# A change to a kernel

A Trainium2 kernel in Tile for eight cores. Each change is traced through the code before it is run; then its result is given, and at the end why.

## The inputs

From the reference program:

~~~python
D_MODEL = 2048
BATCH = 1
SEQ = 256
DEPTH = 2
PLE_DIM = 256
N_MIXERS = 2
RET_HEADS = 8
RET_QK_DIM = D_MODEL // RET_HEADS
RET_V_DIM = 2 * D_MODEL // RET_HEADS
RET_PROJ = 2 * RET_HEADS * RET_QK_DIM + 2 * RET_HEADS * RET_V_DIM
RET_CHUNK = 128
ROPE_BASE = 10000.0
POOL_WIDTH = 2 * D_MODEL
POOL_WINDOWS = (2, 4, 8, 16)
POOL_GROUPS = len(POOL_WINDOWS)
POOL_GROUP_DIM = POOL_WIDTH // POOL_GROUPS
N_RET_LAYERS = (DEPTH + 1) // 2
N_POOL_LAYERS = DEPTH // 2
NORM_EPS = 1e-6
GN_EPS = 1e-5
kernel_name = "retnet_pool_interleaved_hybrid"
_drawn_inputs = setup_float32
def setup_float32(seed: int = 0) -> dict:
    key = jax.random.key(0)
    ks = jax.random.split(key, 16)
    nrm = jax.random.normal
    f32 = jnp.float32
    x = nrm(ks[0], (BATCH, SEQ, D_MODEL), f32)
    p = nrm(ks[1], (DEPTH, BATCH, SEQ, PLE_DIM), f32)
    ret_norm = 1.0 + 0.02 * nrm(ks[2], (N_RET_LAYERS, D_MODEL), f32)
    ret_w_in = nrm(ks[3], (N_RET_LAYERS, D_MODEL, RET_PROJ), f32) * D_MODEL ** -0.5
    ret_w_out = nrm(ks[4], (N_RET_LAYERS, RET_HEADS * RET_V_DIM, D_MODEL), f32) * (RET_HEADS * RET_V_DIM) ** -0.5
    pool_norm = 1.0 + 0.02 * nrm(ks[5], (N_POOL_LAYERS, D_MODEL), f32)
    pool_w_in = nrm(ks[6], (N_POOL_LAYERS, D_MODEL, 2 * POOL_WIDTH), f32) * D_MODEL ** -0.5
    pool_w_group = nrm(ks[7], (N_POOL_LAYERS, POOL_GROUPS, POOL_GROUP_DIM, POOL_GROUP_DIM), f32) * POOL_GROUP_DIM ** -0.5
    pool_scale = 1.0 + 0.1 * nrm(ks[8], (N_POOL_LAYERS, POOL_WIDTH), f32)
    pool_w_out = nrm(ks[9], (N_POOL_LAYERS, POOL_WIDTH, D_MODEL), f32) * POOL_WIDTH ** -0.5
    ple_norm = 1.0 + 0.02 * nrm(ks[10], (DEPTH, D_MODEL), f32)
    ple_w_gate = nrm(ks[11], (DEPTH, D_MODEL, D_MODEL), f32) * D_MODEL ** -0.5
    ple_w_proj = nrm(ks[12], (DEPTH, PLE_DIM, D_MODEL), f32) * PLE_DIM ** -0.5
    final_norm = 1.0 + 0.02 * nrm(ks[13], (D_MODEL,), f32)
    return {"x": x, "p": p, "ret_norm": ret_norm, "ret_w_in": ret_w_in, "ret_w_out": ret_w_out,
            "pool_norm": pool_norm, "pool_w_in": pool_w_in, "pool_w_group": pool_w_group,
            "pool_scale": pool_scale, "pool_w_out": pool_w_out, "ple_norm": ple_norm,
            "ple_w_gate": ple_w_gate, "ple_w_proj": ple_w_proj, "final_norm": final_norm}
def setup_float32(seed=0):
    import zlib
    import numpy as np
    out = dict(_drawn_inputs(seed))
    spreads = {}
    factors = {'ret_norm': 2.847, 'pool_norm': 5.36, 'ple_norm': 50.847, 'final_norm': 7.686}
    for name, (base, spread) in spreads.items():
        noise = np.random.default_rng([zlib.crc32(name.encode()), seed]).standard_normal(out[name].shape)
        drawn = base * np.exp(spread * noise) if base else spread * noise
        out[name] = __import__('jax').numpy.asarray(drawn.astype(out[name].dtype))
    for name, factor in factors.items():
        out[name] = (out[name] * factor).astype(out[name].dtype)
    return out
def setup_inputs():
    return {k: jnp.asarray(v).astype(jnp.bfloat16) for k, v in setup_float32(0).items()}
~~~

## The kernel

This version passes the check below.

~~~python
import numpy as np
import ml_dtypes
import concourse.bass as bass
import concourse.tile as tile
from concourse import mybir
from concourse.libnrt import ArmIdentity
from concourse.replica_groups import get_dma_mask_from_physical
BF = mybir.dt.bfloat16
F32 = mybir.dt.float32
ALU = mybir.AluOpType
ACTF = mybir.ActivationFunctionType
P = 128
D = 2048
S = 256
DK = 256
DV = 512
HEADS = 8
NEPS = 1e-6
GEPS = 1e-5
WINDOWS = (2, 4, 8, 16)
DEPTH = 4
ALL8 = ("core_a", "core_b", "hbm")
GROUPS = [list(range(8))]
ARMS = [ArmIdentity(i, n=128) for i in range(128)]
LOG = {a.logical: i for i, a in enumerate(ARMS)}
PAS = {a.logical: a.pa for a in ARMS}
def input_shard_spec():
    return {
        "ret_w_out": (None, None, ALL8),
        "pool_norm": (None, ALL8),
        "pool_w_group": (None, ("core_a", "core_b"), None, "hbm"),
        "pool_scale": (None, ALL8),
        "pool_w_out": (None, None, ALL8),
        "ple_norm": (None, ALL8),
        "ple_w_gate": (None, None, ALL8),
        "ple_w_proj": (None, None, ALL8),
        "final_norm": (ALL8,),
    }
def _rope_tables():
    freq = 10000.0 ** (-np.linspace(0.0, 1.0, DK // 2, dtype=np.float32))
    ang = freq.astype(np.float32)[:, None] * np.arange(S, dtype=np.float32)[None, :]
    cs = np.stack([np.cos(ang.astype(np.float64)), np.sin(ang.astype(np.float64))], axis=1)
    return np.ascontiguousarray(cs.astype(ml_dtypes.bfloat16))
def _decay_tables():
    h = np.arange(HEADS, dtype=np.float64)
    lg = np.log1p(-(2.0 ** (-5.0 - h)))
    j = np.arange(P)[:, None]
    i = np.arange(P)[None, :]
    d0 = (i - j).astype(np.float64)
    diag = np.where(d0 >= 0, np.exp(np.maximum(d0, 0)[None] * lg[:, None, None]), 0.0)
    off = np.exp((d0 + P)[None] * lg[:, None, None])
    t = np.stack([diag, off], axis=2) * DK ** -0.5
    return np.ascontiguousarray(t.astype(ml_dtypes.bfloat16))
def _pool_tables():
    out = np.zeros((4, P, 3, P), np.float64)
    s = np.arange(P)[:, None]
    t = np.arange(P)[None, :]
    for g, w in enumerate(WINDOWS):
        inside = (s <= t) & (s > t - w)
        eye = np.eye(P)
        out[g, :, 0] = inside / np.minimum(t + 1, w) - eye
        out[g, :, 1] = inside / w - eye
        out[g, :, 2] = (s > t + P - w) / w
    return np.ascontiguousarray(out.astype(ml_dtypes.bfloat16))
class Stream:
    def __init__(self):
        self.now = 0.0
        self.jobs = []
        self.n = 0
    def later(self, delay, fn):
        self.n += 1
        self.jobs.append((self.now + delay, self.n, fn))
        self.jobs.sort()
    def step(self, ns):
        self.now += ns
        while self.jobs and self.jobs[0][0] <= self.now:
            self.jobs.pop(0)[2]()
    def flush(self):
        while self.jobs:
            t, _, fn = self.jobs.pop(0)
            self.now = max(self.now, t)
            fn()
def kernel(tc, ins, outs):
    nc = tc.nc
    out = outs[0]
    rope_c = nc.inline_tensor(_rope_tables(), name="rope_c")
    decay_c = nc.inline_tensor(_decay_tables(), name="decay_c")
    pool_c = nc.inline_tensor(_pool_tables(), name="pool_c")
    ET = mybir.EngineType
    with (
        tc.sbuf_pool(name="sb", bufs=1) as sb,
        tc.psum_pool(name="ps", bufs=1) as ps,
        tc.manual_schedule(engines={ET.PE, ET.SP, ET.Activation, ET.DVE, ET.Pool}),
    ):
        def T(shape, dt=BF, name=None, tag=None, bufs=1):
            return sb.tile(shape, dt, name=name, tag=tag or name, bufs=bufs)
        mmn = [0]
        def mmps(shape):
            mmn[0] += 1
            return ps.tile(shape, F32, name=f"mm{mmn[0]}", tag="mm", bufs=5)
        def tpps(shape):
            mmn[0] += 1
            return ps.tile(shape, BF, name=f"tp{mmn[0]}", tag="tp", bufs=3)
        st = Stream()
        def mm(o, l, r, start, stop):
            nc.tensor.matmul(o, l, r, start=start, stop=stop)
            st.step(r.free_size() / 1.95 if hasattr(r, "free_size") else 130)
        zr = [[T([P, 8, 256], name=f"zr{h}{e}") for e in range(2)] for h in range(2)]
        hr = [[[T([P, 8, 65], F32, name=f"hr{x}{h}{c}") for c in range(2)] for h in range(2)] for x in range(2)]
        hr += hr
        z2r = zr
        dr = [T([P, 512], name=f"dr{h}") for h in range(2)]
        shared = [t[:] for a in zr for t in a]
        shared += [t[:] for x in hr[:2] for a in x for t in a] + [t[:] for t in dr]
        flight = []
        waiting = []
        SYNC = mybir.DependencyInfo(mybir.DependencyClass.Sync, mybir.DependencyReason.DATA)
        def hold(event):
            waiting.append([event, None])
        def event(name, inst):
            for w in waiting:
                if w[0] == name:
                    tc.add_manual_dep(w[1].ins, inst.ins.name, SYNC, reason="exchange first")
        def ld(o, i, gated=True, eng=None):
            ins_ = (eng or nc.sync).dma_start(out=o, in_=i)
            if gated and len(flight) >= DEPTH:
                tc.add_manual_dep(ins_.ins, flight[-DEPTH].ins.name, SYNC, reason="queue depth")
            for w in waiting:
                if w[1] is None:
                    w[1] = ins_
            if gated is not None:
                flight.append(ins_)
        xx = T([P, 2, 4096], name="xx")
        xs = xx[:, 0, :].rearrange("p (h d) -> p h d", h=2)
        xT = xx[:, 1, :].rearrange("p (j s) -> p j s", s=S)
        xv = ins["x"][0].rearrange("(h p) d -> p h d", p=P)
        wz = T([P, 512], name="wz")
        nc.vector.memset(wz[:], 0.0)
        onesq = T([P, P], name="onesq")
        nc.vector.memset(onesq[:], 1.0)
        mhalf = T([P, 1], F32, name="mhalf")
        nc.vector.memset(mhalf[:], -0.5)
        ident = T([P, P], name="ident")
        nc.gpsimd.affine_select(out=ident[:], in_=onesq[:], pattern=[[-1, P]], compare_op=ALU.is_equal,
                                fill=0.0, base=0, channel_multiplier=1)
        def ldx(c0, c1):
            ld(xs[:, :, c0 * 128:c1 * 128], xv[:, :, c0 * 128:c1 * 128], False)
        ldx(0, 4)
        gst = T([16, P], name="gst")
        ld(gst[:], ins["ret_norm"][0].rearrange("(j p) -> j p", p=P), False)
        ldx(4, 8)
        pid = nc.sync.partition_id()
        hb = pid % 2
        grp = pid // 2
        pidp = nc.gpsimd.partition_id()
        pida = nc.scalar.partition_id()
        wq = T([P, 16, 256], name="wq")
        wk = T([P, 16, 256], name="wk")
        wv = T([P, 16, 512], name="wv")
        wg = T([P, 16, 512], name="wg")
        win = ins["ret_w_in"][0].rearrange("(j p) c -> p j c", p=P)
        def ldqk(j0, j1, eng, me, gated):
            js = slice(j0, j1)
            ld(wq[:, js, :], win[:, js, bass.ds(me * 256, 256)], gated, eng)
            ld(wk[:, js, :], win[:, js, bass.ds(me * 256 + 2048, 256)], gated, eng)
        ldqk(0, 2, nc.scalar, pida, False)
        ldqk(2, 4, nc.scalar, pida, False)
        for j0, j1 in ((4, 6), (6, 8), (8, 12), (12, 16)):
            if j0 >= 8:
                ldx(j0, j1)
            ldqk(j0, j1, nc.sync, pid, False)
        rope = T([P, 2, S], name="rope")
        ld(rope[:], rope_c[:, :, :])
        gst2 = T([10, P], name="gst2")
        fgr = T([1, 256], name="fgr")
        small = [(gst2[0:2, :], ins["pool_norm"][0].rearrange("(j p) -> j p", p=P)),
                 (gst2[2:6, :], ins["ple_norm"].rearrange("i (j p) -> (i j) p", p=P)),
                 (gst2[6:10, :], ins["pool_scale"][0].rearrange("(j p) -> j p", p=P)),
                 (fgr[:], ins["final_norm"][:].rearrange("(o c) -> o c", o=1))]
        def ld512(w, src, off, n=16):
            for q in range(n // 2):
                js = slice(q * 2, q * 2 + 2)
                ld(w[:, js, :], src[:, js, bass.ds(off, 512)])
                if q >= 2 and small:
                    ld(*small.pop(0), None)
        def ldwo(w, src, ev):
            sv = src.rearrange("(r e i p) c -> e i p r c", e=2, i=2, p=P)
            for e in range(2):
                for i in range(2):
                    for q in range(2):
                        if (e, i, q) in ev:
                            hold(ev[e, i, q])
                        ld(w[:, e, i * 8 + q * 4:i * 8 + q * 4 + 4, :], sv[e, i, :, q * 4:q * 4 + 4])
        def ldgt(w, src, k):
            sv = src.rearrange("(r k p) c -> k p r c", k=2, p=P)
            for q in range(2):
                ld(w[:, k, q * 4:q * 4 + 4, :], sv[k, :, q * 4:q * 4 + 4, :])
        ld512(wv, win, pid * 512 + 4096)
        decay = T([P, 2, P], name="decay")
        ld(decay[:], decay_c[:, :, :, :][bass.ds(pid, 1)].rearrange("o p t i -> p (o t) i"))
        ld512(wg, win, pid * 512 + 8192)
        wo = T([P, 2, 16, 256], name="wo")
        ldwo(wo, ins["ret_w_out"][0], {(1, 1, 0): "z00"})
        xo = T([P, 2, 256], name="xo")
        nc.gpsimd.tensor_copy(xo[:], xs[:, :, bass.ds(pidp * 256, 256)])
        wgt = [T([P, 2, 8, 256], name="wgt0"), None]
        pl = T([P, 2, 2, 256], name="pl")
        wpr = T([P, 2, 2, 256], name="wpr")
        def ldpl(i):
            ld(pl[:, i], ins["p"][i, 0].rearrange("(h p) c -> p h c", p=P), None)
            ld(wpr[:, i], ins["ple_w_proj"][i].rearrange("(j p) c -> p j c", p=P), None)
        hold("z01")
        ldgt(wgt[0], ins["ple_w_gate"][0], 0)
        ldpl(0)
        hold("z11")
        ldgt(wgt[0], ins["ple_w_gate"][0], 1)
        poolm = T([P, 3, P], name="poolm")
        wpu = wpg = wgr = wo2 = None
        with tc.collective(replica_groups=GROUPS, shared_outs=shared, sems=20) as cc:
            semi = [0]
            joint = {}
            def bcast(dst, src, pair=None):
                if pair in joint:
                    sem, inc0, dst0 = joint.pop(pair)
                else:
                    sem, inc0, dst0 = cc.sems[semi[0]], 0, []
                    semi[0] += 1
                inc = cc.remote_dma_broadcast_einops(dst, src, remote_sem=sem, repeat="R p f -> S p R f")
                if pair is not None and not dst0:
                    joint[pair] = (sem, inc, [dst])
                else:
                    cc.wait_inc(sem, inc0 + inc, acquire=dst0 + [dst])
            def pairx(dst, src):
                sem = cc.sems[semi[0]]
                semi[0] += 1
                for arm in tc.SwitchCoreId([mybir.EngineType.Pool], n=128):
                    to = PAS[arm.logical ^ 1]
                    mask = get_dma_mask_from_physical(LOG[arm.logical], LOG[arm.logical ^ 1])
                    cc.remote_dma(dst, src, remote_sem=sem, pid=to.pnc, routing_id=to.rid, dma_engine_mask=mask)
                cc.wait_inc(sem, bin(mask).count("1"), acquire=[dst])
            def rms(ss, name):
                r = T([P, 1], F32, name=name)
                nc.gpsimd.tensor_tensor(r[:], ss, mhalf[:], ALU.pow)
                return r
            wps = mmps([P, 512])
            for i in range(6):
                mm(wps[:], wz[:, 0:128], wz[:], True, True)
            gain = T([P, 32], F32, name="gain")
            gps = tpps([P, 16])
            nc.tensor.transpose(gps[:], gst[:], ident[0:16, 0:16])
            nc.vector.tensor_copy(gain[:, 0:16], gps[:])
            g_pool = [gain[:, 16 + c:17 + c] for c in range(2)]
            g_ple = [[gain[:, 18 + 2 * i + c:19 + 2 * i + c] for c in range(2)] for i in range(2)]
            fgn = T([P, 256], F32, name="fgn")
            def late_gains():
                gp2 = tpps([P, 10])
                nc.tensor.transpose(gp2[:], gst2[:], ident[0:10, 0:10])
                nc.vector.tensor_copy(gain[:, 16:26], gp2[:])
                fps = mmps([P, 256])
                nc.tensor.matmul(fps[:], onesq[0:1, :], fgr[:], start=True, stop=True)
                nc.scalar.copy(fgn[:], fps[:])
            def xtrans(q):
                tp = tpps([P, 2, S])
                for jj in range(2):
                    j = q * 2 + jj
                    for h in range(2):
                        nc.tensor.transpose(tp[:, jj, h * 128:(h + 1) * 128], xs[:, h, j * 128:(j + 1) * 128], ident[:])
                for jj in range(2):
                    j = q * 2 + jj
                    if q % 2 == 0:
                        nc.vector.tensor_scalar(xT[:, j, :], tp[:, jj, :], gain[:, j:j + 1], None, ALU.mult)
                    else:
                        nc.scalar.activation(xT[:, j, :], tp[:, jj, :], ACTF.Copy, scale=gain[:, j:j + 1])
            qps = mmps([P, 2, S])
            kps = mmps([P, 2, S])
            def qk(q):
                for j in range(q * 2, q * 2 + 2):
                    for w, pt in ((wq, qps), (wk, kps)):
                        wt = w[:, j, :].rearrange("p (m t) -> p t m", t=2)
                        for e in range(2):
                            nc.tensor.matmul(pt[:, e, :], wt[:, e, :], xT[:, j, :], start=(j == 0 and e == 0), stop=(j == 15 and e == 1), skip_group_check=True)
                            st.step(131)
            junk = T([P, 512], name="junk")
            ssx = [T([P, 4], F32, name=f"ssx{h}") for h in range(2)]
            def squares(q):
                for h in range(2):
                    nc.scalar.activation(junk[:], xs[:, h, q * 512:(q + 1) * 512], ACTF.Square, scale=D ** -0.5, accum_out=ssx[h][:, q:q + 1])
            xtrans(0)
            xtrans(1)
            for q in range(8):
                qk(q)
                if q < 6:
                    xtrans(q + 2)
                if q in (1, 3, 5, 7):
                    squares(q // 2)
            rot = []
            for nm, pt in (("q", qps), ("k", kps)):
                a = T([P, 2, S], F32, name="rota", tag="t2k", bufs=3)
                b = T([P, 2, S], F32, name="rotb", tag="t2k", bufs=3)
                o = T([P, 2, S], name=f"rot{nm}")
                nc.vector.tensor_tensor(a[:], pt[:], rope[:, 0:1, :].to_broadcast([P, 2, S]), ALU.mult)
                nc.vector.tensor_tensor(b[:], pt[:], rope[:, 1:2, :].to_broadcast([P, 2, S]), ALU.mult)
                nc.vector.tensor_tensor(o[:, 0, :], a[:, 0, :], b[:, 1, :], ALU.subtract)
                nc.vector.tensor_tensor(o[:, 1, :], a[:, 1, :], b[:, 0, :], ALU.add)
                rot.append(o)
            qr, kr = rot
            rx = []
            for h in range(2):
                s1 = T([P, 1], F32, name=f"s1x{h}")
                jx = T([P, 2], F32, name=f"jx{h}")
                nc.vector.scalar_tensor_tensor(jx[:], ssx[h][:, 0:2], NEPS / 2, ssx[h][:, 2:4], ALU.add, ALU.add, accum_out=s1[:])
                rx.append(rms(s1[:], f"rx{h}"))
            vt = []
            def vproj():
                pv = [mmps([P, 512]) for h in range(2)]
                for j in range(16):
                    for h in range(2):
                        mm(pv[h][:], xT[:, j, h * 128:(h + 1) * 128], wv[:, j, :], j == 0, j == 15)
                for h in range(2):
                    v = T([P, 512], name=f"v{h}")
                    nc.scalar.activation(v[:], pv[h][:], ACTF.Copy, scale=rx[h][:])
                    vt.append(v)
            sct = {}
            def scores(h):
                p = mmps([P, h + 1, P])
                for jb in range(h + 1):
                    for e in range(2):
                        mm(p[:, jb, :], kr[:, e, jb * 128:(jb + 1) * 128], qr[:, e, h * 128:(h + 1) * 128], e == 0, e == 1)
                for jb in range(h + 1):
                    t = T([P, P], name=f"sc{h}{jb}")
                    nc.vector.scalar_tensor_tensor(t[:], p[:, jb, :], rx[jb][:], decay[:, h - jb, :], ALU.mult, ALU.mult)
                    sct[h, jb] = t
            yn = {}
            norms = {}
            powers = {}
            def yproj(h):
                p = mmps([P, 512])
                for jb in range(h + 1):
                    mm(p[:], sct[h, jb][:], vt[jb][:], jb == 0, jb == h)
                stt = T([P, 6], F32, name=f"bst{h}")
                nc.vector.bn_stats(stt[:], p[:])
                mv = T([P, 2], F32, name=f"mv{h}")
                nc.vector.bn_aggr(mv[:], stt[:])
                r2 = T([P, 1], F32, name=f"r2{h}")
                nc.vector.tensor_tensor(r2[:], rx[h][:], rx[h][:], ALU.mult)
                vv = T([P, 1], F32, name=f"vv{h}")
                nc.vector.tensor_scalar(vv[:], mv[:, 1:2], r2[:], GEPS, ALU.mult, ALU.add)
                powers[h] = lambda: nc.gpsimd.tensor_tensor(vv[:], vv[:], mhalf[:], ALU.pow)
                if h == 0:
                    powers[h]()
                y = T([P, 512], name=f"yn{h}")
                yn[h] = y
                def norm(e):
                    es = slice(e * 256, e * 256 + 256)
                    if e == 0:
                        nc.vector.tensor_tensor(vv[:], vv[:], rx[h][:], ALU.mult)
                    nc.vector.tensor_scalar(y[:, es], p[:, es], mv[:, 0:1], vv[:], ALU.subtract, ALU.mult)
                norms[h] = norm
            zt = {}
            def gsilu(h, e, p, r, dst):
                es = slice(e * 256, e * 256 + 256)
                sg = T([P, 256], F32, name="sg", tag="t2k", bufs=3)
                nc.scalar.activation(sg[:], p[:], ACTF.Sigmoid, scale=r[:])
                nc.vector.scalar_tensor_tensor(dst[:, es], p[:], r[:], sg[:], ALU.mult, ALU.mult)
            def sendz(src, e, dst, nm, col=None):
                zp = T([P, 256], name=nm)
                tp = tpps([P, 256])
                for i in range(2):
                    nc.tensor.transpose(tp[:, i * 128:(i + 1) * 128], src[:, (2 * e + i) * 128:(2 * e + i + 1) * 128], ident[:])
                for i in range(2) if col is not None else range(1):
                    cs = slice(i * 128, i * 128 + 128) if col is not None else slice(0, 256)
                    sc_ = gain[:, col + 2 * e + i:col + 2 * e + i + 1] if col is not None else 1.0
                    if e == 0 and col is not None:
                        last = nc.vector.tensor_scalar(zp[:, cs], tp[:, cs], sc_, None, ALU.mult)
                    else:
                        last = nc.scalar.activation(zp[:, cs], tp[:, cs], ACTF.Copy, scale=sc_)
                event(nm.replace("zp", "z") if col is None else nm, last)
                bcast(dst[:], zp[:])
            def gproj(h):
                G = T([P, 512], name=f"Ga{h}", tag=f"G{h}")
                z = T([P, 512], name=f"z{h}")
                for e in range(2):
                    es = slice(e * 256, e * 256 + 256)
                    p = mmps([P, 256])
                    for j in range(16):
                        mm(p[:], xT[:, j, h * 128:(h + 1) * 128], wg[:, j, es], j == 0, j == 15)
                    gsilu(h, e, p, rx[h], G)
                    nc.vector.tensor_tensor(z[:, es], yn[h][:, es], G[:, es], ALU.mult)
                    st.later(2300 if h + e == 0 else 1600, lambda e=e: sendz(z, e, zr[h][e], f"zp{h}{e}"))
            def late_loads():
                nonlocal wpu, wpg, wgr, wo2
                wpu = T([P, 16, 512], name="wpu", tag="xx")
                wpg = T([P, 16, 512], name="wpg", tag="wg")
                pin = ins["pool_w_in"][0].rearrange("(r k p) c -> k p r c", k=2, p=P)
                for q in range(8):
                    ev = {0: "h001", 2: "h011", 4: "h100", 6: "h101"}.get(q)
                    if ev:
                        hold(ev)
                    k, r = q // 4, (q % 4) * 2
                    ld(wpu[:, 2 * q:2 * q + 2, :], pin[k][:, r:r + 2, bass.ds(pid * 512, 512)])
                ld(poolm[:], pool_c[:, :, :, :][bass.ds(grp, 1)].rearrange("o p t i -> p (o t) i"), None)
                wgr = T([P, 8, 512], name="wgr", tag="wk")
                wgv = ins["pool_w_group"][0, 0]
                for q in range(4):
                    off = hb * 512 + q * 256 if q < 2 else 512 - hb * 512 + (q - 2) * 256
                    ld(wgr[:, 2 * q:2 * q + 2, :], wgv[bass.ds(off, 256), :].rearrange("(j p) c -> p j c", p=P))
                for e in range(2):
                    for q in range(4):
                        k, r = q // 2, (q % 2) * 4
                        ld(wpg[:, 4 * q:4 * q + 4, e * 256:e * 256 + 256], pin[k][:, r:r + 4, bass.ds(pid * 512 + 4096 + e * 256, 256)])
                wo2 = T([P, 2, 16, 256], name="wo2", tag="wv")
                ldwo(wo2, ins["pool_w_out"][0], {(0, 1, 1): "z2p00", (1, 1, 0): "z2p01"})
                wgt[1] = T([P, 2, 8, 256], name="wgt1", tag="wq")
                ldpl(1)
                hold("z2p11")
                ldgt(wgt[1], ins["ple_w_gate"][1], 0)
                ldgt(wgt[1], ins["ple_w_gate"][1], 1)
            st.later(5500, lambda: scores(0))
            st.later(5500, lambda: scores(1))
            st.later(7000, late_gains)
            vproj()
            st.later(900, lambda: yproj(0))
            st.later(1400, lambda: norms[0](0))
            st.later(3100, lambda: norms[0](1))
            st.later(3300, lambda: yproj(1))
            st.later(5300, lambda: powers[1]())
            st.later(5900, lambda: norms[1](0))
            st.later(6000, lambda: norms[1](1))
            gproj(0)
            gproj(1)
            late_loads()
            pp = {}
            pT = {}
            def pp_t(i):
                for h in range(2):
                    tp = tpps([P, 256])
                    for c in range(2):
                        nc.tensor.transpose(tp[:, c * 128:(c + 1) * 128], pl[:, i, h, c * 128:(c + 1) * 128], ident[:])
                        st.step(66)
                    pT[i, h] = T([P, 256], name=f"pT{i}{h}")
                    nc.scalar.copy(pT[i, h][:], tp[:])
            def pp_m(i):
                for h in range(2):
                    pm = mmps([P, 256])
                    for c in range(2):
                        mm(pm[:], pT[i, h][:, c * 128:(c + 1) * 128], wpr[:, i, c, :], c == 0, c == 1)
                    t = T([P, 256], F32, name=f"pp{i}{h}")
                    nc.scalar.copy(t[:], pm[:])
                    pp[i, h] = t
            hcur = {}
            for h in range(2):
                hcur[h] = xo[:, h, :]
            def finish(x, h, c, hb_, gcol, wait):
                pay = T([P, 65], F32, name=f"pay{x}{h}{c}")
                jk = T([P, 128], name="jk", bufs=2)
                nc.scalar.activation(jk[:], hb_[:], ACTF.Square, scale=D ** -0.5, accum_out=pay[:, 64:65])
                def go():
                    tp = tpps([P, 128])
                    event(f"h{x}{h}{c}", nc.tensor.transpose(tp[:], hb_[:], ident[:]))
                    nc.vector.tensor_scalar(pay[:, 0:64].bitcast(BF), tp[:], gcol, None, ALU.mult)
                    bcast(hr[x][h][c][:], pay[:], (x, h))
                st.later(wait, go)
            def outproj(x, h, zz, w, gcols):
                hn = T([P, 256], F32, name=f"h{x}{h}")
                pc = [mmps([P, 128]) for c in range(2)]
                for e in range(2):
                    for c in range(2):
                        cs = slice(c * 128, c * 128 + 128)
                        for i in range(2):
                            for r in range(8):
                                mm(pc[c][:], zz[h][e][:, r, i * 128:(i + 1) * 128], w[:, e, i * 8 + r, cs],
                                   e == 0 and r == 0 and i == 0, e == 1 and r == 7 and i == 1)
                        if e == 1:
                            hb_ = T([P, 128], name=f"hb{x}{h}{c}")
                            nc.vector.tensor_tensor(hb_[:], pc[c][:], hcur[h][:, cs], ALU.add)
                            finish(x, h, c, hb_, gcols[c], 700)
                            nc.vector.tensor_tensor(hn[:, cs], pc[c][:], hcur[h][:, cs], ALU.add)
                hcur[h] = hn[:]
            def rstd_of(x, h):
                a = hr[x][h][0][:, :, 64:65]
                b = hr[x][h][1][:, :, 64:65]
                j8 = T([P, 8, 1], F32, name=f"j8{x}{h}")
                s1 = T([P, 1], F32, name=f"sr{x}{h}")
                nc.vector.scalar_tensor_tensor(j8[:], a, NEPS / 8, b, ALU.add, ALU.add, accum_out=s1[:])
                return rms(s1[:], f"rr{x}{h}")
            rst = {}
            last = []
            def gate(i, h, x, xn, gcols):
                hn = T([P, 256], F32, name=f"hg{x}{h}")
                old = hcur[h]
                cs = [slice(c * 128, c * 128 + 128) for c in range(2)]
                def half(c):
                    pc = mmps([P, 128])
                    for k in range(2):
                        for rr in range(8):
                            mm(pc[:], hr[x][h][k][:, rr, 0:64].bitcast(BF), wgt[i][:, k, rr, cs[c]], k == 0 and rr == 0, k == 1 and rr == 7)
                    if h == 0 and c == 0:
                        rst[x, 0] = rstd_of(x, 0)
                    sg = T([P, 128], F32, name="sgg", bufs=4)
                    hb_ = T([P, 128], name=f"hbg{x}{h}{c}") if xn is not None else None
                    res = hn[:, cs[c]] if xn is None else hb_[:]
                    pay = T([P, 65], F32, name=f"pay{'f' if xn is None else xn}{h}{c}")
                    jk = T([P, 128], name="jk", bufs=2)
                    nc.scalar.activation(sg[:], pc[:], ACTF.Sigmoid, scale=rst[x, h][:])
                    def close():
                        nc.scalar.activation(jk[:], res, ACTF.Square, scale=D ** -0.5, accum_out=pay[:, 64:65])
                        if xn is None:
                            bcast(hr[3][h][c][:], pay[:], (3, h))
                    def mul():
                        nc.vector.tensor_tensor(sg[:], sg[:], pp[i, h][:, cs[c]], ALU.mult)
                    def add():
                        nc.vector.tensor_tensor(res, sg[:], old[:, cs[c]], ALU.add)
                        if h == 0 and c == (xn is not None):
                            rst[x, 1] = rstd_of(x, 1)
                    def put():
                        nc.vector.tensor_tensor(pay[:, 0:64].bitcast(BF), res, fgn[:, cs[c]], ALU.mult)
                    def go():
                        tp = tpps([P, 128])
                        event(f"h{xn}{h}{c}", nc.tensor.transpose(tp[:], hb_[:], ident[:]))
                        nc.vector.tensor_scalar(pay[:, 0:64].bitcast(BF), tp[:], gcols[c], None, ALU.mult)
                        bcast(hr[xn][h][c][:], pay[:])
                    def keep():
                        nc.vector.tensor_tensor(hn[:, cs[c]], sg[:], old[:, cs[c]], ALU.add)
                    if xn is not None:
                        st.later(300, lambda: (mul(), add()))
                        st.later(1100, close)
                        st.later(1350, go)
                        st.later(2900, keep)
                    else:
                        while last:
                            last.pop(0)()
                        mul()
                        add()
                        put()
                        last.append(close)
                        if h == c:
                            last.pop()()
                    if xn is None and h + c == 2:
                        nc.scalar.activation(junk[:, 0:1], onesq[:, 0:1], ACTF.Sqrt)
                half(0)
                half(1)
                hcur[h] = hn[:]
            outproj(0, 0, zr, wo, g_ple[0])
            pp_t(0)
            outproj(0, 1, zr, wo, g_ple[0])
            pp_m(0)
            gate(0, 0, 0, 1, g_pool)
            gate(0, 1, 0, 1, g_pool)
            ub = {}
            G2 = {}
            rb = {}
            dT = {}
            rp = {}
            def uproj(h):
                p = mmps([P, 512])
                n = 0
                for k in range(2):
                    for r in range(8):
                        mm(p[:], hr[1][h][k][:, r, 0:64].bitcast(BF), wpu[:, 8 * k + r, :], n == 0, n == 15)
                        n += 1
                rp[h] = rstd_of(1, h)
                u = T([P, 512], name=f"u{h}", tag=f"yn{h}")
                nc.scalar.activation(u[:], p[:], ACTF.Copy, scale=rp[h][:])
                ub[h] = u
                def pool():
                    q = mmps([P, 4, P])
                    for ct in range(4):
                        cs = slice(ct * 128, ct * 128 + 128)
                        if h == 0:
                            mm(q[:, ct, :], ub[0][:, cs], poolm[:, 0, :], True, True)
                        else:
                            mm(q[:, ct, :], ub[0][:, cs], poolm[:, 2, :], True, False)
                            mm(q[:, ct, :], ub[1][:, cs], poolm[:, 1, :], False, True)
                    d = T([P, 512], name=f"dT{h}", tag=f"v{h}")
                    nc.vector.tensor_copy(d[:], q[:].rearrange("p a b -> p (a b)"))
                    dT[h] = d
                    pairx(dr[h][:], d[:])
                st.later(900, pool)
                dg = [T([P, P], name=f"dg{h}{k}") for k in range(2)]
                nc.vector.tensor_scalar(dg[0][:], ident[:], rp[h][:], None, ALU.mult)
                nc.vector.scalar_tensor_tensor(dg[1][:], ident[:], rp[h][:], dg[0][:], ALU.mult, ALU.subtract)
                def spread():
                    q = mmps([P, P])
                    for k in range(2):
                        mm(q[:], onesq[:], dg[k][:], k == 0, k == 1)
                    rb[h] = T([P, 1, P], F32, name=f"rb{h}")
                    nc.scalar.copy(rb[h][:], q[:].rearrange("p (o s) -> p o s", o=1))
                st.later(2600, spread)
            def g2proj(h, e):
                p = mmps([P, 2, P])
                for i in range(2):
                    cs = slice((2 * e + i) * 128, (2 * e + i) * 128 + 128)
                    n = 0
                    for k in range(2):
                        for r in range(8):
                            mm(p[:, i, :], wpg[:, 8 * k + r, cs], hr[1][h][k][:, r, 0:64].bitcast(BF), n == 0, n == 15)
                            n += 1
                t = T([P, 2, P], F32, name="gt", bufs=2)
                sg = T([P, 2, P], F32, name="gs", bufs=2)
                nc.vector.tensor_tensor(t[:], p[:], rb[h][:].to_broadcast([P, 2, P]), ALU.mult)
                nc.scalar.activation(sg[:], t[:], ACTF.Sigmoid)
                G2[h, e] = (t, sg)
            mixed = {}
            def mix_mm(h, e):
                pm = mmps([P, 2, P])
                for i in range(2):
                    cs = slice((2 * e + i) * 128, (2 * e + i) * 128 + 128)
                    for kt in range(8):
                        src = (dT[h] if kt < 4 else dr[h])
                        mm(pm[:, i, :], wgr[:, kt, cs], src[:, (kt % 4) * 128:(kt % 4) * 128 + 128], kt == 0, kt == 7)
                mx = T([P, 2, P], F32, name=f"mx{h}{e}")
                for i in range(2):
                    nc.scalar.activation(mx[:, i, :], pm[:, i, :], ACTF.Copy, scale=gain[:, 22 + 2 * e + i:23 + 2 * e + i])
                mixed[h, e] = mx
            def mix_out(h, e):
                t, sg = G2[h, e]
                zp = T([P, 2, P], name=f"z2p{h}{e}")
                nc.vector.tensor_tensor(t[:], t[:], sg[:], ALU.mult)
                event(f"z2p{h}{e}", nc.vector.tensor_tensor(zp[:], t[:], mixed[h, e][:], ALU.mult))
                bcast(z2r[h][e][:], zp[:].rearrange("p i s -> p (i s)"))
            uproj(0)
            uproj(1)
            mix_mm(0, 0)
            mix_mm(0, 1)
            for e in range(2):
                g2proj(0, e)
                mix_out(0, e)
            for e in range(2):
                g2proj(1, e)
                mix_mm(1, e)
                mix_out(1, e)
            outproj(2, 0, z2r, wo2, g_ple[1])
            pp_t(1)
            outproj(2, 1, z2r, wo2, g_ple[1])
            pp_m(1)
            gate(1, 0, 2, None, None)
            gate(1, 1, 2, None, None)
            st.flush()
        ofa = T([P, 2, 2048], name="ofa", tag="wgt0")
        ofs = [ofa[:, h, :].rearrange("p (r c f) -> p r c f", r=8, c=2) for h in range(2)]
        for h in range(2):
            a = hr[3][h][0][:, :, 64:65]
            b = hr[3][h][1][:, :, 64:65]
            j8 = T([P, 8, 1], F32, name=f"j8f{h}")
            s1 = T([P, 1], F32, name=f"srf{h}")
            nc.vector.scalar_tensor_tensor(j8[:], a, NEPS / 8, b, ALU.add, ALU.add, accum_out=s1[:])
            r = T([P, 1], F32, name=f"rf{h}")
            if h == 0:
                nc.gpsimd.tensor_tensor(r[:], s1[:], mhalf[:], ALU.pow)
            else:
                nc.scalar.activation(r[:], s1[:], ACTF.Sqrt)
                nc.vector.reciprocal(r[:], r[:])
            of = ofs[h]
            def sc(c, r0, r1, eng=None):
                dst, src = of[:, r0:r1, c, :], hr[3][h][c][:, r0:r1, 0:64].bitcast(BF)
                (eng or nc.vector).tensor_scalar(dst, src, r[:], None, ALU.mult)
            rows = out[0, h * 128:(h + 1) * 128, :]
            def put(r0, r1):
                nc.sync.dma_start(out=rows[:, r0 * 256:r1 * 256], in_=ofa[:, h, r0 * 256:r1 * 256])
            for r0, r1 in ((0, 2), (2, 5), (5, 8)):
                sc(0, r0, r1)
                sc(1, r0, r1, nc.gpsimd if h == 0 and r0 == 5 else None)
                put(r0, r1)
~~~

## The check

Each version is built for the chip and then run in the instruction-level simulator with its race detector on. The run must end, and the outputs must be finite and agree with the reference within bounds. A version can fail by a data race, a semaphore race, a deadlock, NaN or inf, wrong values, a read of memory that it has not written, or a refusal by the build. The simulator fills memory that was never written with NaN and refuses most reads of bytes that still belong to an earlier tile. Tile gives a tile its slot at its first write; tiles of one tag take their slots in the order in which the code first writes them, while other ready work may be reordered; a deadlock over slots is found when the kernel is built. The race detector takes semaphore waits and drains, with what follows from them, as order. Queue order serves between TensorE's matmuls and transposes, except in the row-tile case below; on another engine it does not order a compute instruction's write after an earlier compute instruction's read, whatever the distance. It also counts as data races, when nothing orders them, two engines on one PSUM bank and 32-partition quadrant, reads included; two matmuls from different row tiles of one tiling mode into one bank and quadrant; and two Pool instructions in which different Q7 cores both read or both write the same 16 partitions, the cores being counted from each operand's start partition. A wait on an engine's compute instruction covers its earlier compute instructions. Most reads of SBUF or PSUM bytes last written under another tensor's name are refused, padding included.

## Change 1, to the kernel above

~~~diff
--- before.py
+++ after.py
@@ -26,11 +26,11 @@
 PAS = {a.logical: a.pa for a in ARMS}
 def input_shard_spec():
     return {
-        "ret_w_out": (None, None, ALL8),
+        "ret_w_out": (None, "core_a", None),
         "pool_norm": (None, ALL8),
         "pool_w_group": (None, ("core_a", "core_b"), None, "hbm"),
         "pool_scale": (None, ALL8),
-        "pool_w_out": (None, None, ALL8),
+        "pool_w_out": (None, "core_a", None),
         "ple_norm": (None, ALL8),
         "ple_w_gate": (None, None, ALL8),
         "ple_w_proj": (None, None, ALL8),
@@ -105,12 +105,12 @@
         def mm(o, l, r, start, stop):
             nc.tensor.matmul(o, l, r, start=start, stop=stop)
             st.step(r.free_size() / 1.95 if hasattr(r, "free_size") else 130)
-        zr = [[T([P, 8, 256], name=f"zr{h}{e}") for e in range(2)] for h in range(2)]
+        zr = [[[T([P, 3, 256], name=f"zr{x}{h}{e}") for e in range(2)] for h in range(2)] for x in range(2)]
+        pr = [[T([P, 256], name=f"pr{x}{h}") for h in range(2)] for x in range(2)]
         hr = [[[T([P, 8, 65], F32, name=f"hr{x}{h}{c}") for c in range(2)] for h in range(2)] for x in range(2)]
         hr += hr
-        z2r = zr
         dr = [T([P, 512], name=f"dr{h}") for h in range(2)]
-        shared = [t[:] for a in zr for t in a]
+        shared = [t[:] for x in zr for a in x for t in a] + [t[:] for a in pr for t in a]
         shared += [t[:] for x in hr[:2] for a in x for t in a] + [t[:] for t in dr]
         flight = []
         waiting = []
@@ -183,14 +183,15 @@
                 ld(w[:, js, :], src[:, js, bass.ds(off, 512)])
                 if q >= 2 and small:
                     ld(*small.pop(0), None)
+        q4 = pid % 4
+        zrow = [q4 * 512, (q4 // 2 * 2 + (1 - q4 % 2)) * 512, (q4 + 2) % 4 * 512, (3 - q4) * 512]
+        zcol = [(pid + 4) % 8 * 256, pid * 256]
         def ldwo(w, src, ev):
-            sv = src.rearrange("(r e i p) c -> e i p r c", e=2, i=2, p=P)
-            for e in range(2):
-                for i in range(2):
-                    for q in range(2):
-                        if (e, i, q) in ev:
-                            hold(ev[e, i, q])
-                        ld(w[:, e, i * 8 + q * 4:i * 8 + q * 4 + 4, :], sv[e, i, :, q * 4:q * 4 + 4])
+            for c in range(2):
+                for j in range(4):
+                    if 4 * c + j in ev:
+                        hold(ev[4 * c + j])
+                    ld(w[:, c, 4 * j:4 * j + 4, :], src[bass.ds(zrow[j], 512), bass.ds(zcol[c], 256)].rearrange("(t p) c -> p t c", p=P))
         def ldgt(w, src, k):
             sv = src.rearrange("(r k p) c -> k p r c", k=2, p=P)
             for q in range(2):
@@ -200,7 +201,7 @@
         ld(decay[:], decay_c[:, :, :, :][bass.ds(pid, 1)].rearrange("o p t i -> p (o t) i"))
         ld512(wg, win, pid * 512 + 8192)
         wo = T([P, 2, 16, 256], name="wo")
-        ldwo(wo, ins["ret_w_out"][0], {(1, 1, 0): "z00"})
+        ldwo(wo, ins["ret_w_out"][0], {6: "z00"})
         xo = T([P, 2, 256], name="xo")
         nc.gpsimd.tensor_copy(xo[:], xs[:, :, bass.ds(pidp * 256, 256)])
         wgt = [T([P, 2, 8, 256], name="wgt0"), None]
@@ -216,7 +217,7 @@
         ldgt(wgt[0], ins["ple_w_gate"][0], 1)
         poolm = T([P, 3, P], name="poolm")
         wpu = wpg = wgr = wo2 = None
-        with tc.collective(replica_groups=GROUPS, shared_outs=shared, sems=20) as cc:
+        with tc.collective(replica_groups=GROUPS, shared_outs=shared, sems=24) as cc:
             semi = [0]
             joint = {}
             def bcast(dst, src, pair=None):
@@ -230,14 +231,27 @@
                     joint[pair] = (sem, inc, [dst])
                 else:
                     cc.wait_inc(sem, inc0 + inc, acquire=dst0 + [dst])
-            def pairx(dst, src):
+            def send(parts, acquire):
                 sem = cc.sems[semi[0]]
                 semi[0] += 1
                 for arm in tc.SwitchCoreId([mybir.EngineType.Pool], n=128):
-                    to = PAS[arm.logical ^ 1]
-                    mask = get_dma_mask_from_physical(LOG[arm.logical], LOG[arm.logical ^ 1])
-                    cc.remote_dma(dst, src, remote_sem=sem, pid=to.pnc, routing_id=to.rid, dma_engine_mask=mask)
-                cc.wait_inc(sem, bin(mask).count("1"), acquire=[dst])
+                    inc = 0
+                    for dst, src, bits in parts:
+                        to = PAS[arm.logical ^ bits]
+                        mask = get_dma_mask_from_physical(LOG[arm.logical], LOG[arm.logical ^ bits])
+                        cc.remote_dma(dst, src, remote_sem=sem, pid=to.pnc, routing_id=to.rid, dma_engine_mask=mask)
+                        inc += bin(mask).count("1")
+                cc.wait_inc(sem, inc, acquire=[acquire])
+            def pairx(dst, src):
+                send([(dst, src, 1)], dst)
+            zown = {}
+            def zsend(x, h, e, zp):
+                zown[x, h, e] = zp
+                d = zr[x][h][e]
+                send([(d[:, j - 1, :], zp, j) for j in (1, 2, 3)], d[:])
+            def zslot(x, h, e, j, i):
+                cs = slice(i * 128, i * 128 + 128)
+                return zown[x, h, e][:, cs] if j == 0 else zr[x][h][e][:, j - 1, cs]
             def rms(ss, name):
                 r = T([P, 1], F32, name=name)
                 nc.gpsimd.tensor_tensor(r[:], ss, mhalf[:], ALU.pow)
@@ -356,26 +370,18 @@
                         nc.vector.tensor_tensor(vv[:], vv[:], rx[h][:], ALU.mult)
                     nc.vector.tensor_scalar(y[:, es], p[:, es], mv[:, 0:1], vv[:], ALU.subtract, ALU.mult)
                 norms[h] = norm
-            zt = {}
             def gsilu(h, e, p, r, dst):
                 es = slice(e * 256, e * 256 + 256)
                 sg = T([P, 256], F32, name="sg", tag="t2k", bufs=3)
                 nc.scalar.activation(sg[:], p[:], ACTF.Sigmoid, scale=r[:])
                 nc.vector.scalar_tensor_tensor(dst[:, es], p[:], r[:], sg[:], ALU.mult, ALU.mult)
-            def sendz(src, e, dst, nm, col=None):
-                zp = T([P, 256], name=nm)
+            def sendz(src, h, e):
+                zp = T([P, 256], name=f"zp{h}{e}")
                 tp = tpps([P, 256])
                 for i in range(2):
                     nc.tensor.transpose(tp[:, i * 128:(i + 1) * 128], src[:, (2 * e + i) * 128:(2 * e + i + 1) * 128], ident[:])
-                for i in range(2) if col is not None else range(1):
-                    cs = slice(i * 128, i * 128 + 128) if col is not None else slice(0, 256)
-                    sc_ = gain[:, col + 2 * e + i:col + 2 * e + i + 1] if col is not None else 1.0
-                    if e == 0 and col is not None:
-                        last = nc.vector.tensor_scalar(zp[:, cs], tp[:, cs], sc_, None, ALU.mult)
-                    else:
-                        last = nc.scalar.activation(zp[:, cs], tp[:, cs], ACTF.Copy, scale=sc_)
-                event(nm.replace("zp", "z") if col is None else nm, last)
-                bcast(dst[:], zp[:])
+                event(f"z{h}{e}", nc.scalar.copy(zp[:], tp[:]))
+                zsend(0, h, e, zp[:])
             def gproj(h):
                 G = T([P, 512], name=f"Ga{h}", tag=f"G{h}")
                 z = T([P, 512], name=f"z{h}")
@@ -386,7 +392,7 @@
                         mm(p[:], xT[:, j, h * 128:(h + 1) * 128], wg[:, j, es], j == 0, j == 15)
                     gsilu(h, e, p, rx[h], G)
                     nc.vector.tensor_tensor(z[:, es], yn[h][:, es], G[:, es], ALU.mult)
-                    st.later(2300 if h + e == 0 else 1600, lambda e=e: sendz(z, e, zr[h][e], f"zp{h}{e}"))
+                    st.later(2300 if h + e == 0 else 1600, lambda e=e: sendz(z, h, e))
             def late_loads():
                 nonlocal wpu, wpg, wgr, wo2
                 wpu = T([P, 16, 512], name="wpu", tag="xx")
@@ -409,7 +415,7 @@
                         k, r = q // 2, (q % 2) * 4
                         ld(wpg[:, 4 * q:4 * q + 4, e * 256:e * 256 + 256], pin[k][:, r:r + 4, bass.ds(pid * 512 + 4096 + e * 256, 256)])
                 wo2 = T([P, 2, 16, 256], name="wo2", tag="wv")
-                ldwo(wo2, ins["pool_w_out"][0], {(0, 1, 1): "z2p00", (1, 1, 0): "z2p01"})
+                ldwo(wo2, ins["pool_w_out"][0], {3: "z2p00", 6: "z2p01"})
                 wgt[1] = T([P, 2, 8, 256], name="wgt1", tag="wq")
                 ldpl(1)
                 hold("z2p11")
@@ -460,21 +466,36 @@
                     nc.vector.tensor_scalar(pay[:, 0:64].bitcast(BF), tp[:], gcol, None, ALU.mult)
                     bcast(hr[x][h][c][:], pay[:], (x, h))
                 st.later(wait, go)
-            def outproj(x, h, zz, w, gcols):
+            hres = {}
+            def outproj_far(x, h, w):
+                l = x // 2
+                p = mmps([P, 256])
+                for e in range(2):
+                    for j in range(4):
+                        for i in range(2):
+                            mm(p[:], zslot(l, h, e, j, i), w[:, 0, 4 * j + 2 * e + i, :], e + j + i == 0, e + j + i == 5)
+                f = T([P, 256], name=f"far{l}{h}")
+                nc.scalar.copy(f[:], p[:])
+                send([(pr[l][h][:], f[:], 4)], pr[l][h][:])
+                hres[h] = T([P, 256], F32, name=f"hres{l}{h}")
+                def resid():
+                    nc.vector.tensor_tensor(hres[h][:], pr[l][h][:], hcur[h], ALU.add)
+                st.later(1900, resid)
+            def outproj(x, h, w, gcols):
+                l = x // 2
                 hn = T([P, 256], F32, name=f"h{x}{h}")
                 pc = [mmps([P, 128]) for c in range(2)]
                 for e in range(2):
                     for c in range(2):
                         cs = slice(c * 128, c * 128 + 128)
-                        for i in range(2):
-                            for r in range(8):
-                                mm(pc[c][:], zz[h][e][:, r, i * 128:(i + 1) * 128], w[:, e, i * 8 + r, cs],
-                                   e == 0 and r == 0 and i == 0, e == 1 and r == 7 and i == 1)
+                        for j in range(4):
+                            for i in range(2):
+                                mm(pc[c][:], zslot(l, h, e, j, i), w[:, 1, 4 * j + 2 * e + i, cs], e + j + i == 0, e + j + i == 5)
                         if e == 1:
                             hb_ = T([P, 128], name=f"hb{x}{h}{c}")
-                            nc.vector.tensor_tensor(hb_[:], pc[c][:], hcur[h][:, cs], ALU.add)
+                            nc.vector.tensor_tensor(hb_[:], pc[c][:], hres[h][:, cs], ALU.add)
                             finish(x, h, c, hb_, gcols[c], 700)
-                            nc.vector.tensor_tensor(hn[:, cs], pc[c][:], hcur[h][:, cs], ALU.add)
+                            nc.vector.tensor_tensor(hn[:, cs], pc[c][:], hres[h][:, cs], ALU.add)
                 hcur[h] = hn[:]
             def rstd_of(x, h):
                 a = hr[x][h][0][:, :, 64:65]
@@ -540,9 +561,11 @@
                 half(0)
                 half(1)
                 hcur[h] = hn[:]
-            outproj(0, 0, zr, wo, g_ple[0])
+            outproj_far(0, 0, wo)
+            outproj(0, 0, wo, g_ple[0])
+            outproj_far(0, 1, wo)
             pp_t(0)
-            outproj(0, 1, zr, wo, g_ple[0])
+            outproj(0, 1, wo, g_ple[0])
             pp_m(0)
             gate(0, 0, 0, 1, g_pool)
             gate(0, 1, 0, 1, g_pool)
@@ -617,7 +640,7 @@
                 zp = T([P, 2, P], name=f"z2p{h}{e}")
                 nc.vector.tensor_tensor(t[:], t[:], sg[:], ALU.mult)
                 event(f"z2p{h}{e}", nc.vector.tensor_tensor(zp[:], t[:], mixed[h, e][:], ALU.mult))
-                bcast(z2r[h][e][:], zp[:].rearrange("p i s -> p (i s)"))
+                zsend(1, h, e, zp[:].rearrange("p i s -> p (i s)"))
             uproj(0)
             uproj(1)
             mix_mm(0, 0)
@@ -629,9 +652,11 @@
                 g2proj(1, e)
                 mix_mm(1, e)
                 mix_out(1, e)
-            outproj(2, 0, z2r, wo2, g_ple[1])
+            outproj_far(2, 0, wo2)
+            outproj(2, 0, wo2, g_ple[1])
+            outproj_far(2, 1, wo2)
             pp_t(1)
-            outproj(2, 1, z2r, wo2, g_ple[1])
+            outproj(2, 1, wo2, g_ple[1])
             pp_m(1)
             gate(1, 0, 2, None, None)
             gate(1, 1, 2, None, None)
~~~

### Trace

1. Hunks in order.
 - `input_shard_spec`: the two output weights go from column shards `[4096, 256]` to row halves by `core_a`, `[2048, 2048]`.
 - `zr` becomes two generations of `[P, 3, 256]`. `pr` is new (four `[P, 256]`), `z2r` goes, and `shared` lists the new tiles.
 - `zrow`, `zcol` and `ldwo`: new load order and layout `w[:, c, 4*j+t, :]`. The hold keys become 6, 3 and 6.
 - `sems=24`; `send`, `zsend`, `zslot` and `zown` are new, and `pairx` now calls `send`.
 - `sendz` is simplified, and `mix_out` uses `zsend`.
 - `outproj_far` adds a PSUM `mm` tile, a `far` tile, a send to `logical ^ 4`, the `hres` tile and a delayed `resid`. `outproj` adds `hres` instead of `hcur`.
 - The call order is far, near, far, `pp_t`, near, for x = 0 and x = 2.

2. Do the weight slices match the senders? `pool_w_group` is split over `("core_a", "core_b")` by group, and the code uses `grp = pid // 2`, so pid = 4a + 2b + hbm and the local half holds heads 4a to 4a+3. For pid 5, q4 = 1, so `zrow` = 512, 0, 1536, 1024, which are local heads 1, 0, 3, 2: q4 xor j for j = 0..3. For pid 0 it is 0, 512, 1024, 1536; for pid 7 it is 1536, 1024, 512, 0. `zcol` is the columns of pid xor 4, then the core's own. The largest slice ends at row 2048 and column 2048, in bounds.

3. Do the slots match? A sender s writes `d[:, j - 1, :]` on core s xor j, so slot j-1 on core m holds head m xor j, which is `zrow[j]`. Weight tile 4j + 2e + i meets channel block 2e + i of that head. The far sum for columns of pid xor 4 goes to pid xor 4, which adds its own half. The values are right, with only bf16 rounding added in `far`.

4. Semaphores. Before: z 4, x0 2 (joint), gate 4, pair 2, z2 4, x2 2, x3 2 = 20. Four far sends make 24, equal to `sems=24`. Each `send` has its own semaphore, reset nowhere, and `inc` sums three masks for z. `inc` survives the loop from the last arm, so it assumes equal bit counts in every arm; the body of `get_dma_mask_from_physical` is not printed, and nothing printed shows that it differs.

5. Lost ordering from dropping the eight-way z broadcast: is `hr[2]`, which is `hr[0]`, overwritten remotely while a peer still reads it? A core sends x = 2 payloads only after `uproj`, whose matmuls read `hr[1]` slots from all eight cores. Each of those was sent after the peer's gate matmuls on `hr[0]` of the same h. For `hr[3]`, the gate reads `hr[2]` from all eight, sent after each peer's `g2proj` in TensorE order. The order holds without z. `zr` generations are separate, so no reuse exists there.

6. Holds. Old key (1,1,0) was load 6 of 8, and (0,1,1) was load 3. New keys 6 and 3 are the same positions, and names `z00`, `z2p00`, `z2p01` are still passed to `event`. `z00` does not need `wo`, and `z2p00` and `z2p01` do not need `wo2`. No cycle.

7. Space and PSUM. `zr` drops from 16384 to 12288 bytes per partition; `pr` 2048, `far` 2048 and `hres` 4096 bring the net growth to 4096. A rough sum of the tags is near 190 KiB, under the roughly 208 KiB the Trainium skill's SBUF page leaves usable. The far tile and two `pc` tiles fit five `mm` slots. `nc.scalar.copy` from PSUM to SBUF bf16 is legal, and so is `resid` with SBUF operands.

8. `zown` is looked up while the code is emitted. Is each entry there? `sendz(h=1, e=1)` is queued 1600 after `gproj(1)`. `outproj_far(0, 0)` steps 16 × 256/1.95 = 2100, so it fires in there, before `outproj_far(0, 1)` asks for it. The entries for h = 0 fired during `gproj(1)`. This closes.

9. Is `hres[h]` written in emission order before it is read? The write is `st.later(1900, resid)`, registered after the far matmuls and the send. The read is `nc.vector.tensor_tensor(hb_[:], pc[c][:], hres[h][:, cs], ALU.add)` at e == 1, c == 0. Before it, `outproj` issues (e0,c0), (e0,c1), (e1,c0): each 4 × 2 = 8 matmuls, 24 in all. Each has `r = w[:, 1, ..., cs]` with 128 columns and steps 128/1.95 = 65.6. The clock has moved 24 × 65.64 = 1575, less than 1900. `resid` has not been emitted.

10. Could the clock run differently? If `free_size` were missing, every step would be 130 and 24 steps would make 3120. But then `vproj` would take 32 × 130 = 4160, and `yproj(0)` at 4160 + 900 = 5060 would run ahead of `scores(0)` at 5500 and miss `sct[0, 0]`. The passing code excludes that. A count in bytes would also give 3150, but the hand-written `st.step(131)` for 256 columns and `st.step(66)` for 128 agree with columns over 1.95. Its definition is not printed; columns is the reading the code supports.

11. Can anything else advance the clock between? Jobs pending at the start of `outproj(0, 0)`: the last `sendz` has fired and holds no `mm`; `finish` is queued only after the read. So 1575 stands. For h = 1, `pp_t(0)` adds 4 × 66 = 264 between: 264 + 1575 = 1839, again below 1900. The same figures apply for x = 2.

12. The consequence by hand for `hres00`, columns 0 to 127: the VectorE add for `hb00` with c = 0 is emitted, then the `hn[:, 0:128]` add. Five matmuls of c = 1 later (29 × 65.64 = 1903) `resid` is emitted, and it is the first write of the tile. The c = 1 adds follow it correctly. Tile takes dependencies from emission order, so the c = 0 adds have no producer: `hres00` has no slot or data when they read it. `hres` has its own name and tag, so nothing else wrote those bytes under that name.

13. Weighing. Routing, weights, semaphores, holds and space all close. The one fault is certain on every schedule under the column reading: the first `hb_` add reads `hres00` before any write of it. This is met in the first `outproj`, before any numeric comparison; NaN would be only its later effect. The forecast is a read of a never written tile. The remaining doubt is the unit of `free_size`.

Verdict before the run: it reads memory that it has not written, or goes out of bounds (chance of passing: 14 in 100).

### Result

The version read memory that it had not written, or went out of bounds.

~~~text
concourse.bass_interp.WorkerFailure: Worker process crashed during simulation: 1 (exit code 1), 2 (exit code 1), 3 (exit code 1), 4 (exit code 1), 5 (exit code 1), 6 (exit code 1), 7 (exit code 1), 8 (exit code 1)
Worker 1 raised RuntimeError: Attempt to read data for sbuf tensor hres00_2310 (id: 98) accessed memory that's uninitialized
(The other workers' errors are in this exception's `raised`, and on stderr.)
~~~

## Trying a fix

Steps 9, 11 and 12 found this fault: `hres00` in the message is `hres[0]` of the first `outproj`, read after 1575 on the stream clock while `resid` waits for 1900. With h = 1 the read comes at 1839. A delay below 1575 mends all four calls.

~~~diff
--- before.py
+++ after.py
@@ -481,5 +481,5 @@
                 def resid():
                     nc.vector.tensor_tensor(hres[h][:], pr[l][h][:], hcur[h], ALU.add)
-                st.later(1900, resid)
+                st.later(1500, resid)
             def outproj(x, h, w, gcols):
                 l = x // 2
~~~

At 1500 `resid` is emitted by the 23rd near matmul for h = 0 and earlier for h = 1, before the first `hb_` add and before `hcur[h]` is replaced. Semaphores, space and sends stay as they were. The far send precedes `resid`, so waiting for the partner closes no cycle. What remains is a fault the crash hid: the increment count towards `logical ^ 4`, reuse of `hr`, or rounding. Chance of passing: 84 in 100.

The patched version passed the check.

The passing run confirms that the delay alone was at fault, and that the increment count towards `logical ^ 4`, the reuse of `hr` and the rounding, which the forecast left open, pass the check; it was not run on a chip. The patch cures the fault and gives up only 400 of delay on the emission clock. Calling `resid` once in `outproj`, before the first `hb_` add, should also mend it, without a margin to count; that was not run.

## Why change 1 failed

The deciding rule comes from the code: a job given to `Stream.later` runs only when `step` has moved the emission clock to its due time, or at the final `st.flush()`. A read emitted before the tile's first write has no producer to wait for.

In the first passing kernel the add read `hcur[h]`, in the calls with x = 0 already set to `xo[:, h, :]`.

A chip would be harmed (not run): by the code, whatever bytes lie in the unwritten tile would enter `hb000` and columns 0 to 127 of `h00`, and so the broadcast payload.

The trace in hindsight. Step 9 decided it, with step 11 confirming that nothing else moves the clock.

One name needs care: the tile that step 12 calls `hb00` with c = 0 is `hb000` in the code.

Step 10 rested on the unprinted `free_size` definition; the failure, and its removal by the delay of 1500 alone, support columns. Step 4 rested on the unprinted body of `get_dma_mask_from_physical`. The patched version keeps those masks, the semaphores, the routing, the weight slices and the space total unchanged, so the check accepts what steps 2 to 7 closed. The trace named no second fault.

To carry over. When a change defers a tile's first write through an emission clock such as `st.later`, add up the `step` amounts up to the first reader in each call and compare that sum with the delay.
